# A change to a kernel

A Trainium2 kernel in raw Bass. Each change is traced through the code before it is run; then its result is given, and at the end why.

## The inputs

From the reference program:

~~~python
D_MODEL = 1024
BATCH = 1
SEQ = 512
DEPTH = 2
DEC_BATCH = 8
DEC_SEQ = 16
PAST_LEN = 1024
CHUNK = 64
A_HEADS = 16
A_HEAD_DIM = 64
A_WIDTH = A_HEADS * A_HEAD_DIM
A_DECAY_RANK = 64
A_ICLR_RANK = 64
A_GATE_RANK = 128
A_COLS = 3 * A_WIDTH + A_DECAY_RANK + A_ICLR_RANK + A_GATE_RANK
A_GN_EPS = 64e-5
B_HEADS = 4
B_KEY_DIM = 256
B_VAL_DIM = 512
B_QK_WIDTH = B_HEADS * B_KEY_DIM
B_V_WIDTH = B_HEADS * B_VAL_DIM
B_COLS = 2 * B_QK_WIDTH + 2 * B_V_WIDTH
GATE_COLS = 2 * D_MODEL
IN_COLS = A_COLS + B_COLS + GATE_COLS
FFN_HIDDEN = 4 * D_MODEL
ROPE_BASE = 10000.0
NORM_EPS = 1e-6
kernel_name = 'hybrid_rwkv7_retention_streaming_encoder_step'
_drawn_inputs = setup_inputs
def setup_inputs(seed: int = 0) -> dict:
    key = jax.random.key(seed)
    ks = jax.random.split(key, 32)
    f32 = jnp.float32
    def nrm(i, shape, scale):
        return jax.random.normal(ks[i], shape, f32) * scale
    return {
        'x_prompt': nrm(0, (BATCH, SEQ, D_MODEL), 1.0),
        'x_sample': nrm(1, (DEC_BATCH, DEC_SEQ, D_MODEL), 1.0),
        'state_shift': nrm(2, (DEPTH, DEC_BATCH, A_COLS), 1.0),
        'state_rwkv': nrm(3, (DEPTH, DEC_BATCH, A_HEADS, A_HEAD_DIM, A_HEAD_DIM), 0.3),
        'state_ret': nrm(4, (DEPTH, DEC_BATCH, B_HEADS, B_KEY_DIM, B_VAL_DIM), 0.3),
        'c_prompt': nrm(5, (BATCH, D_MODEL), 1.0),
        'c_sample': nrm(6, (DEC_BATCH, D_MODEL), 1.0),
        'ada_w': nrm(7, (DEPTH, D_MODEL, 6 * D_MODEL), 0.5 * D_MODEL ** -0.5),
        'ada_b': nrm(8, (DEPTH, 6 * D_MODEL), 0.02),
        'norm_pre': 1.0 + nrm(9, (DEPTH, 2, D_MODEL), 0.02),
        'norm_post': 1.0 + nrm(10, (DEPTH, 2, D_MODEL), 0.02),
        'w_in': nrm(11, (DEPTH, D_MODEL, IN_COLS), D_MODEL ** -0.5),
        'a_mu': jax.random.uniform(ks[12], (DEPTH, A_COLS), f32, 0.0, 1.0),
        'a_w0': jax.random.uniform(ks[13], (DEPTH, A_WIDTH), f32, -6.0, -1.0),
        'a_w2': nrm(14, (DEPTH, A_DECAY_RANK, A_WIDTH), 0.1),
        'a_a0': nrm(15, (DEPTH, A_WIDTH), 0.1),
        'a_a2': nrm(16, (DEPTH, A_ICLR_RANK, A_WIDTH), 0.5 * A_ICLR_RANK ** -0.5),
        'a_g2': nrm(17, (DEPTH, A_GATE_RANK, A_WIDTH), A_GATE_RANK ** -0.5),
        'a_kk': 0.85 + nrm(18, (DEPTH, A_WIDTH), 0.05),
        'a_ka': 1.0 + nrm(19, (DEPTH, A_WIDTH), 0.05),
        'a_rk': nrm(20, (DEPTH, A_HEADS, A_HEAD_DIM), 0.1),
        'a_ln_w': 1.0 + nrm(21, (DEPTH, A_WIDTH), 0.02),
        'a_ln_b': nrm(22, (DEPTH, A_WIDTH), 0.02),
        'w_branch_a': nrm(23, (DEPTH, A_WIDTH, D_MODEL), A_WIDTH ** -0.5),
        'w_branch_b': nrm(24, (DEPTH, B_V_WIDTH, D_MODEL), B_V_WIDTH ** -0.5),
        'w_out': nrm(25, (DEPTH, D_MODEL, D_MODEL), D_MODEL ** -0.5),
        'w_ffn_up': nrm(26, (DEPTH, D_MODEL, FFN_HIDDEN), D_MODEL ** -0.5),
        'w_ffn_down': nrm(27, (DEPTH, FFN_HIDDEN, D_MODEL), FFN_HIDDEN ** -0.5),
    }
def setup_inputs(seed=0):
    import zlib
    import numpy as np
    out = dict(_drawn_inputs(seed))
    spreads = {}
    factors = {'norm_post': 4.794, 'a_ln_w': 8.0, 'a_ln_b': 8.0}
    for name, (base, spread) in spreads.items():
        noise = np.random.default_rng([zlib.crc32(name.encode()), seed]).standard_normal(out[name].shape)
        drawn = base * np.exp(spread * noise) if base else spread * noise
        out[name] = __import__('jax').numpy.asarray(drawn.astype(out[name].dtype))
    for name, factor in factors.items():
        out[name] = (out[name] * factor).astype(out[name].dtype)
    return out
~~~

## The kernel

This version passes the check below. Parts that the changes do not touch are left out, as marked.

~~~python
import numpy as np
import concourse.bass as bass
from concourse import mybir
from contextlib import ExitStack
F32 = mybir.dt.float32
F32R = mybir.dt.float32r
ACT = mybir.ActivationFunctionType
ALU = mybir.AluOpType
D = 1024
DEPTH = 2
SEQ, DEC_B, DEC_T, PAST = 512, 8, 16, 1024
TOK = SEQ + DEC_B * DEC_T
HALF = TOK // 2
NBLK = TOK // 128
PB = SEQ // 128
KD = D // 128
# ... lines 17 to 19 left out
RH, RK, RV = 4, 256, 512
FFN = 4 * D
LEVELS = 7
S_LEVELS = 4
# ... lines 24 to 29 left out
C_LC = 896
C_HM = C_LC + 64 * LEVELS
# ... lines 32 to 44 left out
def shape_constants():
# ... lines 46 to 55 left out
    for lv in range(LEVELS - 1):
        m = 1 << lv
        low = (row // (2 * m) == col // (2 * m)) & (row // m % 2 == 1) & (col // m % 2 == 0)
        high = (row // (2 * m) == col // (2 * m)) & (row // m % 2 == 0) & (col // m % 2 == 1)
        at = C_LC if lv == 0 else C_LC + 64 + 64 * lv
        c[:, at:at + 64] = low | (row == col)
        if lv == 0:
            c[:, C_LC + 64:C_LC + 128] = high | (row == col)
# ... lines 64 to 98 left out
POINTS = {"in": 2, "v": 1, "s": 1, "y": 1, "x": 1, "t": 1, "z": 1, "lt": 0, "la": 2, "lb": 2, "lb6": 1, "uw": 1, "ca": 1, "cb": 1, "cb3": 3, "pre": 1, "pre1": 2, "pre2": 2, "post": 2, "end": 99}
# ... lines 100 to 106 left out
def jobs_of_layer():
    jobs = [("lora", 2, 8, "a"), ("rkv0", 3, 8, "a")]
    jobs += [(n, OWN_TILES[n] + 3 * (n[1].isdigit() and int(n[1]) < PAIRS - 1), 8, "a") for n in FILLS]
    jobs.append(("ba", 8, 8, "v"))
    for h in range(RH):
        jobs.append((f"bb{h}", 8, 4, "v"))
    jobs.append(("out", 8, 8, "v"))
    for f in range(8):
        jobs.append((f"up{f}", 4, 8, "a"))
        jobs.append((f"down{f}", 8, 4, "v"))
    return jobs
def number_jobs():
    start, freed_by, kt = {}, [], []
    for l in range(DEPTH):
        for name, n, k, by in jobs_of_layer():
            start[l, name] = len(freed_by)
            freed_by += [by] * n
            kt += [k] * n
    return start, freed_by, kt
def rw_groups(lv):
    return (0, 1, 2) if lv < S_LEVELS else (0, 1)
def group_blocks(g):
    return range(4 * g, min(4 * g + 4, 2 * NBLK))
TURNS = (("v", 4), ("v", 0), ("v", 1), ("v", 2), ("v", 3), ("k", 4, 0), ("k", 1, 2), ("k", 3))
STEPS = [(b, k) for b in (0, 1, 4, 5) for k in range(2)]
# ... lines 132 to 138 stand in the diff
    "ve_tr": [n for b in range(NBLK) for n in [f"s{2 * b}", f"s{2 * b + 1}"] + [f"e{b // 2}"] * (b % 2 or b == PB)],
    "ve_in": ["x0.0", "x0.1", "x0.2"] + [f"T{n}" for n in LEVEL_GROUPS],
    "ve_gn": ["yc", "var", "gr", "gm", "ya"],
    "ve_pr": ["sk", "kr", "rk", "kb", "bo", "ea", "ab"],
    "ve_ch": ["u0", "ss1", "u1", "ss2", "u2", "u4", "ss3", "um", "u3", "ss4", "snew"],
    "ac_tr": [f"t{b}" for b in range(NBLK)],
    "ac_in": ["z"] + [f"X{n}" for n in LEVEL_GROUPS] + ["uw"],
    "ac_gn": ["sq", "sd"],
    "ac_pr": ["sig0", "sig1", "sq", "nr", "ea", "exp"],
    "ac_ch": ["sT", "su", "y", "spo", "sout"],
    "pe_rt": [f"a{i}" for i in range(8)] + ["st0", "s0", "s1", "st1", "s2", "s3", "st2", "s4", "y0", "st3", "y1", "st4", "y2", "x0", "y3",
                                           "st5", "x1", "st6", "x2", "st7", "ys", "x3", "rs", "sp0", "sp1", "xs"],
    "ve_rt": ["ks", "st0", "p0", "p1", "st1", "p2", "p3", "st2", "p4", "st3", "r0", "r1", "st4", "r2", "m0", "r3", "st5", "m1", "lo0",
              "st6", "m2", "lo1", "st7", "m3", "lo2", "r4", "lo3", "m4", "lo4"],
    "ac_rt": [f"a{i}" for i in range(8)] + ["sd0", "sd1", "e0", "sd2", "e1", "sd3", "e2", "e3", "hi0", "hi1", "hi2", "sq4", "sd4", "e4", "sp0",
                                            "hi3", "sp1", "hi4"],
    "ve_ro": ["rope"],
}
ADA_N = 256
ADA_LAYER = 6 * D // ADA_N
ADA_FIRST = 2 * D // ADA_N
ADA_OUT = (0, 0, 2, 2, 2, 2, 2, 2)
ADA_POST, ADA_PRE = 4, 1
ADA_UP, ADA_DOWN = (0, 2, 2, 2, 2, 2, 2, 2), (0, 2, 2, 1, 1, 1, 1, 1)
ADA_AHEAD = ADA_FIRST + sum(ADA_OUT)
# ... lines 164 to 189 left out
def build(nc, io, outs, scratch):
    START, FREED_BY, KT = number_jobs()
    TILES = len(FREED_BY)
    PEV, VEV, ACV = marks_pe(), marks_ve(), marks_ac()
    def freed(g, by):
        return FREED_BY[:g].count(by)
    with ExitStack() as ctx:
# ... lines 197 to 203 left out
        c1 = sb("c1", NC1)
# ... lines 205 to 213 left out
        ps = ctx.enter_context(nc.psum_tensor("ps", [128, 8, 512], F32))
# ... lines 215 to 220 left out
        ident, bones, ones = c1[:, C_ID:C_ID + 128], c1[:, C_BD:C_BD + 128], c1[:, C_ONE:C_ONE + 128]
# ... lines 222 to 230 left out
        X, at = cut(0, KD * TOK, TOK)
# ... lines 232 to 247 left out
        def first_tile(n):
            at_ = KD * ADA_N * (n % 6)
            if n % 6 < 2:
                return acc[:, at_:at_ + KD * ADA_N]
# ... lines 252 to 270 left out
        SC = sc.rearrange("p (m w n) -> p m w n", w=4, n=128)
        LTI, BRT, AKT, KRT = (SC[:, :, w] for w in range(4))
        XX = AKT
# ... lines 274 to 277 left out
        XTF, at = cut(at, 2 * NBLK * 128, 128)
# ... lines 279 to 282 left out
        T1 = U.rearrange("p t (q n) -> p (t q) n", n=64)
# ... lines 284 to 319 left out
        ve_order, ac_order = sem("ve_order"), sem("ac_order")
        w_in = [sem("w_in0"), sem("w_in1")]
        hi_done, lo_done, mm_done = sem("hi_done"), sem("lo_done"), sem("mm_done")
        psum_read_a, psum_read_v = sem("psum_read_a"), sem("psum_read_v")
        tmp_used, relu_done, sq_done, up_sq = sem("tmp_used"), sem("relu_done"), sem("sq_done"), sem("up_sq")
        const_in, par_in, ada_in, x_in, ret_in, rw_in, lw_in, m_in, x_back = (
            sem("const_in"), sem("par_in"), [sem("ada_in0"), sem("ada_in1")], sem("x_in"), sem("ret_in"), sem("rw_in"),
            sem("lw_in"), [sem(f"m_in{t}") for t in range(KD)], sem("x_back"))
        sr_in = [sem(f"sr_in{i}") for i in range(3)]
        sr_out = [sem(f"sr_out{i}") for i in range(3)]
        ada_first, ct_zero = [sem(f"ada_first{n}") for n in range(ADA_FIRST)], sem("ct_zero")
        ada_used, ada_row, ada_turned = sem("ada_used"), sem("ada_row"), sem("ada_turned")
        z_out, qk_in, vg_in, sg_in = [sem("z_out0"), sem("z_out1")], sem("qk_in"), sem("vg_in"), sem("sg_in")
        x_out, m_out, rw_out, sh_out, y_out, kp_out = (
            sem("x_out"), sem("m_out"), sem("rw_out"), sem("sh_out"), sem("y_out"), sem("kp_out"))
        zero_done = sem("zero_done")
        def halves(a):
            return a.rearrange("p (h n) -> p h n", h=2)
        def five_blocks(b):
            return ps[:, b:b + 2, :].rearrange("p a n -> p (a n)")[:, 0:TOK]
        def token_sums(b):
            return ps[:, b, 448:448 + 2 * NBLK].rearrange("p (b q) -> p b q", q=2)
        def output_bank(j):
            return ps[:, 2 + 3 * (j % 2):5 + 3 * (j % 2), :].rearrange("p a (h n) -> p (a h) n", n=256)[:, 0:NBLK]
        token_rows = ps[:, 7, 384:384 + 2 * NBLK].rearrange("p (t q) -> p t q", q=2)
        def half(q):
# ... lines 346 to 351 stand in the diff
        up_v = io["w_ffn_up"].rearrange("l (k p) (c n) -> l c p k n", p=128, n=128)
        down_v = io["w_ffn_down"].rearrange("l (f k p) (c n) -> l f c p k n", p=128, k=4, n=128)
        ba_v = io["w_branch_a"].rearrange("l (k p) (c n) -> l c p k n", p=128, n=128)
        bb_v = io["w_branch_b"].rearrange("l (f k p) (c n) -> l f c p k n", p=128, k=4, n=128)
        out_v = io["w_out"].rearrange("l (k p) (c n) -> l c p k n", p=128, n=128)
        ada_v = io["ada_w"].rearrange("l (k p) (c n) -> l c p k n", p=128, n=ADA_N)
        def weight_of(l, name, i):
            if name == "lora":
                return w_in_v[l, 24 + i]
            if name == "rkv0":
                return w_in_v[l, 8 * i]
            if name == "ba":
                return ba_v[l, (i + KD - 2) % KD]
            if name == "out":
                return out_v[l, i]
            if name in FILLS:
                _, kind, i = filler(l, name)[i]
                if kind == "rkv":
                    return w_in_v[l, int(name[1]) + 1 + 8 * i]
                if i >= GATE0:
                    return w_in_v[l, 74 + i - GATE0]
                if i >= Z_ALL:
                    return w_in_v[l, 82 + i - Z_ALL]
                h, i = divmod(i, 12)
                base = 26 + 2 * h + i if i < 2 else 34 + 2 * h + i - 2 if i < 4 else 42 + 4 * h + i - 4 if i < 8 else 58 + 4 * h + i - 8
# ... lines 377 to 396 left out
        def part_of(l, name, emit, each=1):
            tiles_, units = units_in(name)
            at_ = [0]
            def point(where):
                count = POINTS[where if where in POINTS else where.rstrip("0123456789")] * each
                for _ in range(min(count, tiles_ * units - at_[0])):
                    emit(at_[0] // units, at_[0] % units)
                    at_[0] += 1
# ... lines 405 to 410 left out
        def wait_mark(eng, which, *key):
            s_, v_ = {"pe": (pe_mark, PEV), "ve": (ve_mark, VEV), "ac": (ac_mark, ACV)}[which]
            eng.wait_ge(s_, v_[key])
# ... lines 414 to 416 left out
        def _(sp):
# ... lines 418 to 439 left out
            sp.dma_start(c1[:], io["const1"]).then_inc(const_in, 16)
# ... lines 441 to 454 left out
        def _(po):
# ... lines 456 to 461 left out
            for l in range(DEPTH):
# ... lines 463 to 469 left out
                for r0, nm, col in rows:
                    src = io[nm][l]
                    src = src.rearrange("a b -> (a b)") if len(src.shape) == 2 else src
                    n = src.shape[0] // 128
                    po.dma_start(PR[r0:r0 + n, col:col + 128], src.rearrange("(t n) -> t n", n=128)).then_inc(par_in, 16)
# ... lines 475 to 485 left out
                po.dma_start(scratch["x"], X).then_inc(x_out, 16)
                wait_mark(po, "ve", l, "h0.3")
                po.wait_ge(x_out, 16 * (l + 1))
                po.memset(XTF, 0.0).then_inc(zero_done, 1)
                for p in range(PAIRS):
                    n = PAIRS * l + p
                    po.wait_ge(rw_out, 96 * n)
                    for e in range(2):
                        for q in range(2):
                            po.dma_start(SN[half(e), :, half(q)], io["state_rwkv"][l, e:DEC_B:2, 2 * p + q].rearrange("b v k -> v b k")).then_inc(rw_in, 16)
                    wait_stage(po, "ac_ch", n, "sout")
                    for q in range(2):
                        for e in range(2):
                            po.dma_start(outs[6][l, e:DEC_B:2, 2 * p + q].rearrange("b v k -> v b k"), SN[half(e), :, half(q)]).then_inc(rw_out, 16)
                        po.dma_start(outs[3][l, 0, 2 * p + q], SPO[0:64, half(q)]).then_inc(rw_out, 16)
# ... lines 501 to 503 left out
                def queries_and_keys(h):
                    po.dma_start(QK, scratch["z"][12 * h:12 * h + 4].rearrange("t p n -> p t n")).then_inc(qk_in, 16)
                    for a, src, n in HEAD_CONSTS:
                        po.dma_start(C2[:, 2 * TOK + a:2 * TOK + a + n], io["const2"][:, src + n * h:src + n * (h + 1)]).then_inc(ret_in, 16)
# ... lines 508 to 564 left out
                po.dma_start(X, scratch["x"]).then_inc(x_back, 16)
# ... lines 566 to 579 left out
            for j in range(4):
                wait_mark(po, "ac", DEPTH - 1, f"o.{j}")
                cols = slice(256 * j, 256 * j + 256)
# ... lines 583 to 587 left out
        def _(pe):
# ... lines 589 to 593 left out
            def mm(out, lhsT, rhs, start=True, stop=True):
                return pe.matmul(out, lhsT, rhs, start=start, stop=stop, skip_group_check=True)
            def tr(out, in_):
                n = in_.shape[0]
                return pe.transpose(out, in_, c1[0:n, C_ID:C_ID + n])
# ... lines 599 to 606 left out
            def ada_turn():
                m = to_turn.pop()
                pe.wait_ge(ada_row, m + 1)
                for j in range(2):
                    t = 2 * (m % ADA_LAYER) + j
                    last = mm(ps[:, turned_bank(m), NSTREAM * t:NSTREAM * t + NSTREAM], ROW[:, m % 2, 128 * j:128 * j + 128], c1[:, C_SEL:C_SEL + NSTREAM])
# ... lines 613 to 630 left out
            def gemm(l, name, parts=(), beside=None):
# ... lines 632 to 657 left out
                def tile(g, i, s):
# ... lines 659 to 663 left out
                    elif behind:
# ... lines 665 to 676 left out
            def channel_sums(mat, src, n, bank):
                for hf in range(2):
                    for i in range(n):
                        last = mm(ps[:, bank + hf, 0:HALF], mat, src[:, i, HALF * hf:HALF * hf + HALF], i == 0, i == n - 1)
# ... lines 681 to 686 left out
            def head_sums(src):
                for b in range(NBLK):
                    last = mm(token_rows[:, b], src[:, block_of(b)], c1[:, C_HM:C_HM + 2])
# ... lines 690 to 711 left out
            def prepare(l, p):
                n, ch = PAIRS * l + p, block_of(p)
                lora2 = lambda bank, q, hf: mm(ps[:, bank, 0:HALF], lw[half(q), ch], ZL[half(q), 0, HALF * hf:HALF * hf + HALF])
                if p:
                    wait_stage(pe, "ac_in", n - 1, "z")
# ... lines 717 to 735 left out
            def group_norm(l, p):
                n = PAIRS * l + p
                yield
                if p < PAIRS - 1:
                    wait_stage(pe, "ac_in", n + 1, "z")
# ... lines 741 to 757 left out
            def flat(bank, c, n):
                return ps[:, bank + c // 512, c % 512:c % 512 + n]
# ... lines 760 to 767 left out
            def rwkv(l, p):
# ... lines 769 to 774 left out
                for b in range(NBLK):
                    if b >= 2:
                        W("ac_tr", f"t{b - 2}")
                    elif b == 0 and p:
                        wait_stage(pe, "ac_ch", n - 1, "y")
                    for j, src in enumerate((kk, ic, k_b, v_b)):
                        last = tr(ps[:, 6 + b % 2, block_of(j)], src[:, block_of(b)])
                    M(last, "pe_tr", f"t{b}")
                    bank = 2 if b % 2 else 4
                    if b >= 2:
                        W("ve_tr", f"s{2 * b - 3}")
                    elif p and b == 0:
                        wait_stage(pe, "ve_ch", n - 1, "snew")
                    elif p:
                        wait_stage(pe, "ac_ch", n - 1, "spo")
                        wait_stage(pe, "ac_ch", n - 1, "sout")
                    for w, src in enumerate((ic, k_b)):
                        for q in range(2):
                            last = mm(ps[:, bank + q, 256 * w:256 * w + 256], src[half(q), block_of(b)], KR2[p % 2][half(q), :, block_of(b)])
                    M(last, "pe_tr", f"s{b}")
                    point(f"t{b}" if b < PB else "z")
                W("ac_tr", f"t{PB}")
                W("ve_tr", f"s{2 * NBLK - 1}")
                for m in range(2 * NBLK):
                    last = mm(flat(5, 64 * m, 64), AKT[:, m], TOKB[:, 4 * (m // 2) + 3, half(m % 2)])
                M(last, "pe_in", "z")
                point("z")
                next(side, None)
                for g in range(3):
                    W("ve_tr", f"e{g}")
                    for m in group_blocks(g):
                        for d in range(2):
                            last = mm(ps[half(d), 2 + g, 64 * (m % 4):64 * (m % 4) + 64], LTI[half(d), m, half(d)], ident[half(d), half(d)])
# ... lines 808 to 842 stand in the diff
                W("ac_in", f"X{S_LEVELS - 1}.2")
                for g in (0, 1):
                    W("ac_in", f"X{LEVELS - 1}.{g}")
                for m in range(2 * NBLK):
                    b, q = m // 2, m % 2
                    mm(ps[:, 2 + q, 64 * b:64 * b + 64], XTF[:, m], Z_[:, m], b == 0, True)
                for m in range(2, 2 * NBLK):
                    b, q = m // 2, m % 2
                    last = mm(ps[half(q), 4, block_of(b)] if b < PB else ps[half(q), 7, 0:128], TOKB[:, 4 * b, half(q)], XTF[:, m])
                M(last, "pe_in", "uw")
                point("uw")
                next(side, None)
                W("ac_in", "uw")
                for c in range(PB):
                    if c:
                        W("ve_ch", f"ss{c}")
                        for q in range(2):
                            last = mm(ps[:, 2 + q, 64 * c:64 * c + 64], WT[half(q), c], SS[half(q), :], False, True)
                        M(last, "pe_ch", f"u{c}")
                        if c == 2:
                            W("ac_ch", "su")
                            for q in range(2):
                                last = mm(ps[:, 2 + q, 64 * PB:64 * PB + 64], SU[half(q), :], ident[half(q), half(q)], False, True)
                            M(last, "pe_ch", "us")
                        for q in range(2):
                            mm(ps[half(q), 7, block_of(c)], SS[half(q), :], r_b[half(q), block_of(c)], False, False)
                    for q in range(2):
                        mm(ps[half(q), 4, 0:64], TOKB[:, 4 * c + 2, half(q)], TOKB[:, 4 * c + 3, half(q)], True, False)
                    for q in range(2):
                        mm(ps[half(q), 7, block_of(c)], TOKB[:, 4 * c + 3, half(q)], KRT[:, 2 * c + q], c == 0, False)
# ... lines 873 to 875 left out
                    for q in range(2):
                        last = mm(ps[half(q), 4, 0:64], TOKB[:, 4 * c + 1, half(q)], U[:, c, half(q)], False, True)
                    M(last, "pe_ch", f"new{c}")
                    for q in range(2):
                        last = mm(ps[half(q), 7, block_of(c)], U[:, c, half(q)], BRT[:, 2 * c + q], False, True)
# ... lines 881 to 889 left out
                    if c == 1:
                        W("ac_ch", "sT")
                        for b in range(DEC_B):
                            for q in range(2):
                                last = mm(ps[half(q), 6, 32 * b:32 * b + 32], STS[half(q), b // 2, b % 2], WRS[half(q), b // 4, b % 4], b == 0, True)
                        M(last, "pe_ch", "su")
                    if c == 3:
                        sample = ps[:, 6, 0:256].rearrange("p (b n) -> p b n", n=2 * DEC_T)[:, :, DEC_T:2 * DEC_T]
                        W("ve_ch", "um")
                        for q in range(2):
                            mm(sample[half(q)], TOKB[:, 4 * PB + 3, half(q)], KRT[:, 2 * PB + q], False, False)
                        for q in range(2):
                            last = mm(sample[half(q)], U[:, PB, half(q)], BRT[:, 2 * PB + q], False, True)
# ... lines 903 to 905 left out
                        for w, src in ((1, UM), (2, VM)):
                            for q in range(2):
                                for r in range(4):
                                    rows = slice(32 * r, 32 * r + 32)
                                    last = mm(ps[half(q), 2 + r, 0:128], TOKB[rows, 4 * PB + w, half(q)], src[rows, q], w == 1, w == 2)
# ... lines 911 to 921 left out
            def retention(l, h):
# ... lines 923 to 926 left out
                def bank(u):
                    return 5 + u % 3
                def step(j):
# ... lines 930 to 943 left out
                    for s in range(2):
                        b = b0 + 2 * s
                        rows = slice(32 * (b // 2), 32 * (b // 2) + 32)
                        last = mm(ps[:, 2 + s, :], KSP[rows, b % 2, 128 * k:128 * k + 128], VT[rows, PB])
                    M(last, f"st{j}")
                def scores(b):
                    m = SEQ - 128 * b if b < PB else 128
                    for j in range(2):
                        last = mm(ps[:, bank(8 + b), 0:m], QK[:, 2 + j, block_of(b)], QK[:, j, 128 * b:128 * b + m], j == 0, j == 1)
                    M(last, f"s{b}")
                def values(b):
                    at_ = 0
                    for j in range(b + 1):
                        c = at_ + 128 * (b - j)
                        last = mm(ps[:, bank((13, 14, 15, 17)[b]), :], PT[:, c:c + 128], VT[:, j], j == 0, j == b)
                        at_ += SEQ - 128 * j
                    M(last, f"y{b}")
                def turn_back(b, u):
                    for v in range(4):
                        last = tr(ps[:, bank(u), block_of(v)], YT[:, b % 3, block_of(v)])
                    M(last, f"x{b}" if b < PB else "xs")
                def prompt_state(k, u):
                    for b in range(PB):
                        last = mm(ps[:, bank(u), :], KP[:, b, 128 * k:128 * k + 128], VT[:, b], b == 0, b == PB - 1)
# ... lines 968 to 971 left out
                for i, (what, *blocks) in enumerate(TURNS):
                    if i >= 3:
                        W("ac_rt", f"a{i - 3}")
                    elif h and i == 2:
                        wait_stage(pe, "ve_rt", n - 1, "m4")
                    elif h:
# ... lines 978 to 981 left out
                    for b in blocks:
                        for j in range(4 if what == "v" else 2):
                            last = tr(ps[:, bank(i), 128 * c:128 * c + 128], (VY[:, j] if what == "v" else QK[:, 2 + j])[:, block_of(b)])
# ... lines 985 to 1034 left out
                for half_ in range(2):
                    for v in range(2):
                        last = mm(ps[half(v), 4, 256 * half_:256 * half_ + 256], PT[:, 1280 + 64 * half_:1280 + 64 * half_ + 64],
# ... lines 1038 to 1044 left out
                M(mm(ps[:, 2, 0:2], c1[:, C_PM:C_PM + 128], RQ[:, PB:PB + 2]), "rs")
# ... lines 1046 to 1053 left out
            def spread_root(l, name, tag, bank):
                wait_mark(pe, "ve", l, "rs" + tag)
                for b in range(NBLK):
                    last = tr(five_blocks(bank)[:, block_of(b)], RT[:, b, 0:1].to_broadcast([128, 128]))
# ... lines 1058 to 1084 left out
            for l in range(DEPTH):
                if l == 0:
# ... lines 1087 to 1094 left out
                    for b in range(NBLK):
                        if b == 4:
                            wait_mark(pe, "ac", l, "x0")
# ... lines 1098 to 1125 left out
                gemm(l, "out", [(l, f"ms{j}") for j in range(4)], (lambda i: ada(ADA_OUT[i])) if l == 0 else None)
# ... lines 1127 to 1152 left out
            for j in range(4):
# ... lines 1154 to 1156 left out
                for b in range(NBLK):
                    for k in range(2):
                        last = tr(output_bank(j)[:, b, 128 * k:128 * k + 128], X[:, 2 * j + k, block_of(b)])
                mark(last, DEPTH - 1, f"o.{j}")
        @block.scalar
        def _(ac):
            mark_n, order_n = [0], [0]
            def do(out, in_, f=ACT.Copy, **kw):
                order_n[0] += 1
                ac.activation(out, in_, f, **kw).then_inc(ac_order, 1)
                ac.wait_ge(ac_order, order_n[0])
# ... lines 1168 to 1185 left out
            def modulation(first, end):
                ac.wait_ge(ada_turned, end)
                t0, t1_ = (2 * (m % ADA_LAYER) for m in (first, end - 1))
                cols = slice(NSTREAM * t0, NSTREAM * (t1_ + 2))
                do(mod[:, cols], ps[:, turned_bank(first), cols])
            def gemm(l, name, beside=None):
                g0, n, kt = START[l, name], *next((j[1], j[2]) for j in jobs_of_layer() if j[0] == name)
                t0 = 32 * l + (4 * int(name[2:]) if name[:2] == "up" else 0)
                def tile(g, i, s):
                    par_ = i % 2 if isinstance(i, int) else (s - g0) % 2
                    if FREED_BY[g0] == "a":
                        ac.wait_ge(mm_done, g + 1)
                        src = two_banks(2 * s)
                        if name == "lora":
                            ac.activation(halves(ZL[:, i]), src, ACT.Copy).then_inc(psum_read_a, 1)
                        elif name.startswith("rkv"):
                            ac.activation(halves(RAW[:, i]), src, ACT.Copy).then_inc(psum_read_a, 1)
                        else:
                            if i + t0 >= 2:
                                ac.wait_ge(tmp_used, i + t0 - 1)
                            ac.activation(halves(TM[:, par_]), src, ACT.Relu).then_inc(psum_read_a, 1)
# ... lines 1207 to 1250 left out
            def squares(l, tag, ready=None):
                for j in range(4):
                    two = slice(2 * j, 2 * j + 2)
                    if ready:
                        ready(j)
                    do(S1[:, two], X[:, two], ACT.Square)
# ... lines 1257 to 1295 left out
            def prepare(l, p):
                n = PAIRS * l + p
                col = lambda c: par[:, c + p:c + p + 1]
                lo_, hi_ = slice(0, HALF), slice(HALF, TOK)
# ... lines 1300 to 1348 left out
                if p:
                    yield from group_norm(l, p - 1)
                else:
                    for _ in range(8):
                        yield
                if p < PAIRS - 1:
                    yield from prepare(l, p + 1)
            def rwkv(l, p):
                n = PAIRS * l + p
                W = lambda stage, name: wait_stage(ac, stage, n, name)
                M = lambda stage, name: done(stage, n, name)
                point, side = evictions_of(l, f"f{p}"), beside_of(l, p)
                for b in range(NBLK):
                    W("pe_tr", f"t{b}")
                    do(TOKB[:, 4 * b:4 * b + 4], ps[:, 6 + b % 2, :].rearrange("p (t n) -> p t n", n=128))
                    M("ac_tr", f"t{b}")
                    point(f"t{b}" if b < PB else "z")
                W("pe_in", "z")
                do(Z_.rearrange("p m n -> p (m n)"), five_blocks(5))
                M("ac_in", "z")
                point("z")
                next(side, None)
                point("lt")
                next(side, None)
                for lv in range(1, LEVELS):
# ... lines 1374 to 1392 stand in the diff
                W("pe_in", "uw")
                by_stream = lambda a: a.rearrange("p (m b t) -> p m b t", m=2, t=DEC_T)
                do(WT[:, 1:PB], ps[:, 4, 128:512].rearrange("p (t n) -> p t n", n=128))
                do(WRS[:, :, :, 0:DEC_T], by_stream(ps[:, 7, 0:128]))
                do(WRS[:, :, :, DEC_T:2 * DEC_T], by_stream(RR[:, p % 2, SEQ:TOK]))
                M("ac_in", "uw")
                point("uw")
                next(side, None)
                for c in range(PB):
                    point(f"ca{c}")
                    next(side, None)
                    if c == 0:
                        W("pe_ch", "sT")
                        for e in range(2):
                            do(STS[:, 2 * e:2 * e + 2], ps[:, 5 + e, 0:256].rearrange("p (m e v) -> p m e v", e=2, v=64))
                        M("ac_ch", "sT")
                    if c == 1:
                        W("pe_ch", "su")
                        do(SU.rearrange("p (b t) -> p b t", t=DEC_T), ps[:, 6, 0:256].rearrange("p (b n) -> p b n", n=2 * DEC_T)[:, :, 0:DEC_T])
                        M("ac_ch", "su")
                    if c == 3:
                        W("pe_ch", "y")
                        if p:
                            wait_stage(ac, "ve_gn", n - 1, "ya")
                            ac.wait_ge(ya_lo, PAIRS * l + min(p, 4))
# ... lines 1418 to 1433 left out
            def retention(l, h):
# ... lines 1435 to 1439 left out
                def bank(u):
# ... lines 1441 to 1446 left out
                def root(b, u):
# ... lines 1448 to 1450 left out
                    do(YT[:, b % 3], bank(u), ACT.Square, accum_out=RQ[:, b:b + 1])
                    do(RQ[:, b:b + 1], RQ[:, b:b + 1], ACT.Sqrt, scale=1.0 / RV, bias=c1[:, C_EPS:C_EPS + 1])
                    M(f"sd{b}")
                def scaled(b, u):
                    W("ve_rt", f"r{b}")
                    if b == 3:
                        W("pe_rt", "x0")
                    do(YT[:, b % 3], bank(u), scale=RQ[:, b:b + 1])
# ... lines 1459 to 1463 left out
                for i, (what, *blocks) in enumerate(TURNS):
# ... lines 1465 to 1469 left out
                    if what == "v":
                        do(VT[:, blocks[0]], bank(i))
                    else:
                        for j, b in enumerate(blocks):
                            src = bank(i)[:, RK * j:RK * j + RK]
                            if b == PB:
                                do(KPS, src)
                            else:
                                do(KP[:, b], src, scale=H_KP[:, b:b + 1])
# ... lines 1479 to 1520 left out
                do(RQ[:, PB:PB + 2], ps[:, 2, 0:2], ACT.Sqrt, scale=1.0 / RV, bias=c1[:, C_EPS:C_EPS + 1])
# ... lines 1522 to 1528 left out
                do(YT[:, 2], bank(21))
# ... lines 1530 to 1534 left out
                do(YT[:, 0], bank(22))
# ... lines 1536 to 1541 left out
            for l in range(DEPTH):
                if l == 0:
# ... lines 1544 to 1553 left out
                    for b in range(NBLK):
                        wait_mark(ac, "pe", l, f"x{b}")
                        do(X[:, :, 128 * b:128 * b + 128], ps[:, 2 * (b % 4):2 * (b % 4) + 2, :].rearrange("p a (t n) -> p (a t) n", n=128))
# ... lines 1557 to 1643 left out
        def _(ve):
# ... lines 1645 to 1650 left out
            ts = lambda o, a, s1, s2, o0, o1=ALU.bypass: after(ve.tensor_scalar(o, a, s1, s2, o0, o1) if s2 is not None else ve.tensor_scalar(o, a, s1, None, o0))
# ... lines 1652 to 1667 left out
            def gemm(l, name, beside=None):
# ... lines 1669 to 1672 left out
                def tile(g, i, s):
                    par_ = i % 2 if isinstance(i, int) else (s - g0) % 2
                    src = two_banks(2 * s)
                    if name[:2] in ("bb", "ou", "do"):
                        ve.wait_ge(mm_done, g + 1)
                        dst = halves((ACC if name[0] == "b" else S1)[:, i])
                        if name[-1] == "0" or name == "out":
                            ve.tensor_copy(dst, src).then_inc(psum_read_v, 1)
                        else:
                            ve.wait_ge(psum_read_v, i + (freed(g0, "v") - 7))
                            ve.tensor_tensor(dst, src, dst, ADD).then_inc(psum_read_v, 1)
                    elif name[:2] == "up":
# ... lines 1685 to 1706 left out
            def inverse_root(l, tag, pe_name, bank):
                wait_mark(ve, "pe", l, pe_name)
                ts(RT, token_sums(bank), 1.0 / D, EPS, MUL_, ADD)
# ... lines 1710 to 1718 left out
            def of_stream(w):
                return w[:, :, 1:NSTREAM, None].to_broadcast([128, 2, DEC_B, DEC_T])
            ALL_SCALES = tuple((2 * w + post, 24 * w + 8 + 8 * post, (P_POST if post else P_PRE) + 8 * w, post) for w in range(2) for post in range(2))
            def modulated(l, name, tiles_, scales):
                wait_mark(ve, "ac", l, name)
                a, b = tiles_
                tt(MOD[:, a:b], MOD[:, a:b], par[:, P_ADA + a:P_ADA + b, None].to_broadcast([128, b - a, NSTREAM]), ADD)
                for which, t, g, post in scales:
                    gain = par[:, g:g + 8, None].to_broadcast([128, KD, NSTREAM])
# ... lines 1728 to 1731 left out
            def pre_norm(l, tag, w, pe_name, before=None):
# ... lines 1733 to 1737 left out
                for j in range(5):
                    if j < 4:
                        two = slice(2 * j, 2 * j + 2)
                        tt(S1[:, two], X[:, two], RS[:, None, :].to_broadcast([128, 2, TOK]), MUL_)
# ... lines 1742 to 1744 left out
                    if j:
                        wait_mark(ve, "ac", l, f"hi{tag}.{j - 1}")
                        two = slice(2 * j - 2, 2 * j)
                        tt(H[1][:, two], S1[:, two], H[0][:, two].bitcast(F32), SUB)
                        mark(l, f"h{tag}.{j - 1}")
            def post_norm(l, tag, w, pe_name, done):
                inverse_root(l, tag, pe_name, 1)
                wait_mark(ve, "pe", l, pe_name + "b")
                for j in range(4):
                    two = slice(2 * j, 2 * j + 2)
                    tt(S1[:, two], S1[:, two], five_blocks(0)[:, None, :].to_broadcast([128, 2, TOK]), MUL_)
                    for t in (2 * j, 2 * j + 1):
                        stt(X[:, t, 0:SEQ], S1[:, t, 0:SEQ], MUL[:, 2 * w + 1, t, 0:1], X[:, t, 0:SEQ], MUL_, ADD)
                    tt(by_stream(S1[:, two]), by_stream(S1[:, two]), of_stream(MUL[:, 2 * w + 1, two]), MUL_)
                    tt(by_stream(X[:, two]), by_stream(X[:, two]), by_stream(S1[:, two]), ADD)
# ... lines 1760 to 1773 left out
            def widen(out, rows):
                after(ve.tensor_copy(out.rearrange("p (b q n) -> p b q n", b=NBLK, q=2), rows[:, :, :, None].to_broadcast([128, NBLK, 2, 64])))
# ... lines 1776 to 1785 left out
            def prepare(l, p):
# ... lines 1787 to 1800 left out
                after(ve.tensor_tensor_scan(cu, c1[:, C_RM:C_RM + TOK], lam, 0.0, MUL_, ADD))
# ... lines 1802 to 1817 left out
                tt(cp, cp, MID[:, :, None].to_broadcast([128, PB, 128]), SUB)
# ... lines 1819 to 1880 left out
            def rwkv(l, p):
                n = PAIRS * l + p
                W = lambda stage, name: wait_stage(ve, stage, n, name)
                M = lambda stage, name: done(stage, n, name)
                point, side = low_parts_of(l, f"f{p}"), beside_of(l, p)
                for b in range(NBLK):
                    bank = 2 if b % 2 else 4
                    W("pe_tr", f"s{b}")
                    masks = c1[:, C_SU:C_SU + 512].rearrange("p (t s n) -> p t s n", t=2, n=128)[:, :, int(b == PB)]
                    for q in range(2):
                        m = 2 * b + q
                        tt(SC[:, m].rearrange("p (w t) n -> p w t n", t=2), ps[:, bank + q, :].rearrange("p (w t n) -> p w t n", w=2, n=128),
                           masks[:, None, :, :].to_broadcast([128, 2, 2, 128]), MUL_)
                        M("ve_tr", f"s{m}")
                    if b % 2 or b == PB:
                        g = b // 2
                        ms = slice(4 * g, 2 * b + 2)
                        tt(LTI[:, ms], LTI[:, ms], ident[:, None, :].to_broadcast([128, 2 * b + 2 - 4 * g, 128]), ADD)
                        M("ve_tr", f"e{g}")
                    point(f"t{b}" if b < PB else "z")
                point("z")
                next(side, None)
                for g in range(3):
                    k = 2 if g == 2 else 4
                    ms = slice(4 * g, 4 * g + k)
# ... lines 1906 to 1912 stand in the diff
                    M("ve_in", f"x0.{g}")
                point("lt")
                next(side, None)
                for lv in range(1, LEVELS):
                    for g in rw_groups(lv):
                        W("pe_in", f"T{lv}.{g}")
                        k = 2 if g == 2 else 4
                        src = ps[:, 2 + g, 0:64 * k].rearrange("p (t n) -> p t n", n=64)
                        if lv == LEVELS - 1:
                            after(ve.tensor_copy(T1[64:128, 4 * g:4 * g + k], src[64:128]))
                        else:
                            c = C_LC + 64 + 64 * lv
                            tt(T1[:, 4 * g:4 * g + k], src, c1[:, None, c:c + 64].to_broadcast([128, k, 64]), MUL_)
                        M("ve_in", f"T{lv}.{g}")
                    point(f"la{lv}")
                    next(side, None)
                    point(f"lb{lv}")
                    next(side, None)
                point("uw")
                next(side, None)
                parity = c1[:, None, C_EP:C_EP + 2, None].to_broadcast([128, 2, 2, 64])
                by_parity = lambda a: a.rearrange("p q (e v) -> p q e v", v=64)
                both = lambda a: a.rearrange("p (q v) -> p q v", v=64)[:, :, None, :].to_broadcast([128, 2, 2, 64])
                def take(c):
                    after(ve.tensor_copy(U[:, c].rearrange("p (q v) -> p q v", v=64), ps[:, 2:4, 64 * c:64 * c + 64]))
                    M("ve_ch", f"u{c}")
                F = FP[:, p % 2]
                W("pe_in", "uw")
# ... lines 1941 to 1969 left out
                tt(TNS, TNS, PCS[:, p % 2].rearrange("p (m e) -> p m e", e=2)[:, :, :, None].to_broadcast([128, 4, 2, 64]), MUL_)
                M("ve_ch", "snew")
                point("end")
            def rope(l, h):
# ... lines 1974 to 1976 left out
                for j in (0, 2):
                    for hf in range(2):
                        sl = slice(HALF * hf, HALF * hf + HALF)
# ... lines 1980 to 1991 left out
                for e in range(2):
                    for k in range(2):
                        tt(QDP[:, k, e:DEC_B:2, DEC_T * e:DEC_T * e + DEC_T], QK[:, k, SEQ:TOK].rearrange("p (b t) -> p b t", t=DEC_T)[:, e:DEC_B:2],
                           H_QD[:, None, :].to_broadcast([128, 4, DEC_T]), MUL_)
                done("ve_ro", n, "rope")
                yield
            def sums_of(l, name, each):
                g0, units = START[l, name], units_in(name)[1]
                def beside(i, q):
# ... lines 2001 to 2004 left out
                    if q == units - 1:
# ... lines 2006 to 2012 left out
                        elif name == "bb0":
# ... lines 2014 to 2021 left out
            def retention(l, h, own_turning):
# ... lines 2023 to 2029 left out
                def bank(u):
# ... lines 2031 to 2036 left out
                def masked(b):
                    W("pe_rt", f"s{b}")
                    m = SEQ - 128 * b if b < PB else 128
                    at_ = sum(SEQ - 128 * j for j in range(b))
                    tt(PT[:, at_:at_ + m], bank(8 + b)[:, 0:m], H_MW[:, 0:m] if b < PB else H_MS, MUL_)
# ... lines 2042 to 2047 left out
                def gated(b, u):
# ... lines 2049 to 2051 left out
                    tt(SG[:, :, block_of(b)], bank(u).rearrange("p (t n) -> p t n", n=128), SG[:, :, block_of(b)], MUL_)
# ... lines 2053 to 2118 left out
                for i in range(2):
                    spread = lambda a: a[:, :, SEQ + 64 * i:SEQ + 64 * i + 64].rearrange("p (v c) n -> p c v n", c=2)
                    tt(spread(SG), bank(23)[:, 256 * i:256 * i + 256].rearrange("p (c v n) -> p c v n", c=2, v=2), spread(SG), MUL_)
# ... lines 2122 to 2127 left out
            for l in range(DEPTH):
# ... lines 2129 to 2179 left out
                def low_part(j):
                    wait_mark(ve, "ac", l, f"mh{j}")
                    tt(H[1][:, 2 * j:2 * j + 2], ACC[:, 2 * j:2 * j + 2], H[0][:, 2 * j:2 * j + 2].bitcast(F32), SUB)
                    mark(l, f"ms{j}")
# ... lines 2184 to 2217 left out
def program(nc, shapes):
    io = {n: nc.dram_tensor(f"in_{n}_dram", s, F32, kind="ExternalInput").ap() for n, s in shapes.items()}
# ... lines 2220 to 2232 left out
~~~

## The check

Each version is built for the chip and then run in the instruction-level simulator with its race detector on. The run must end, and the outputs must be finite and agree with the reference within bounds. A version can fail by a data race, a semaphore race, a deadlock, NaN or inf, wrong values, a read of memory that it has not written, or a refusal by the build. The simulator fills memory that was never written with NaN and refuses most reads of bytes that still belong to an earlier tile. The race detector takes semaphore waits and drains, with what follows from them, as order. Queue order serves between TensorE's matmuls and transposes, except in the row-tile case below; on another engine it does not order a compute instruction's write after an earlier compute instruction's read, whatever the distance. It also counts as data races, when nothing orders them, two engines on one PSUM bank and 32-partition quadrant, reads included; two matmuls from different row tiles of one tiling mode into one bank and quadrant; and two Pool instructions in which different Q7 cores both read or both write the same 16 partitions, the cores being counted from each operand's start partition. A wait on an engine's compute instruction covers its earlier compute instructions. Most reads of SBUF or PSUM bytes last written under another tensor's name are refused, padding included.

## Change 1, to the kernel above

~~~diff
--- before.py
+++ after.py
@@ -132,7 +132,7 @@
 LEVEL_GROUPS = [f"{lv}.{g}" for lv in range(1, LEVELS) for g in rw_groups(lv)]
 STAGES = {
     "pe_tr": [f"{w}{b}" for b in range(NBLK) for w in "ts"],
-    "pe_in": ["z", "lt0", "lt1", "lt2"] + [f"{w}{lv}.{g}" for lv in range(1, LEVELS) for w in "TX" for g in rw_groups(lv)] + ["uw"],
+    "pe_in": ["z", "lt0", "lt1", "lt2"] + [f"{w}{lv}.{g}" for lv in range(1, LEVELS) for w in "TX" for g in rw_groups(lv) if w == "T" or g < 2] + ["uw"],
     "pe_gn": ["gn1", "rows", "over", "gate"],
     "pe_pr": ["wi0", "wi1", "ss", "kb", "bs"],
     "pe_ch": ["new0", "sT", "u1", "new1", "su", "u2", "us", "new2", "u3", "new3", "y", "snew", "spo", "sout"],
@@ -346,6 +346,12 @@
             return slice(64 * q, 64 * q + 64)
         def block_of(b):
             return slice(128 * b, 128 * b + 128)
+        def side_of(m, d):
+            return half(1 - d) if m // 4 == 1 else half(d)
+        def level_products(g, k):
+            if g != 1:
+                return ps[:, 2 + g, 0:128 * k].rearrange("p (t w n) -> p t w n", w=2, n=64)
+            return ps[:, 3:5, :].rearrange("p a n -> p (a n)")[:, 0:1024].rearrange("p (w t n) -> p t w n", w=4, n=64)[:, :, 0::3]
         def two_banks(b):
             return ps[:, b:b + 2, 0:HALF]
         w_in_v = io["w_in"].rearrange("l (k p) (c n) -> l c p k n", p=128, n=128)
@@ -808,35 +814,65 @@
                     M(last, "pe_in", f"lt{g}")
                 point("lt")
                 next(side, None)
+                def product_t(m, d):
+                    to = slice(64 * (m % 4), 64 * (m % 4) + 64)
+                    return mm(ps[side_of(m, d), 2 + m // 4, to], LTI[half(d), m, half(d)], XX[half(d), m, 0:64])
+                def product_x(m, d):
+                    s_, at_ = side_of(m, d), 64 * (m % 4) if m // 4 == 1 else 128 * (m % 4)
+                    return mm(ps[half(d), 2 + m // 4, at_:at_ + 64], XX[s_, m, 64:128], T1[s_, m])
+                def product_xt(m, d):
+                    s_ = side_of(m, d)
+                    bank, at_ = (4, 256 + 64 * (m % 4)) if m // 4 == 1 else (2 + m // 4, 128 * (m % 4) + 64)
+                    return mm(ps[s_, bank, at_:at_ + 64], T1[s_, m], XX[s_, m, 64:128])
+                def in_fours(lv, what, products):
+                    ends = {}
+                    for i in range(4):
+                        for of, g, ds in products:
+                            for d in ds:
+                                ends[g] = of(4 * g + i, d)
+                            if i == 3 and of is products[-1][0]:
+                                M(ends[g], "pe_in", f"{what}{lv}.{g}")
                 for lv in range(1, LEVELS):
-                    for g in rw_groups(lv):
-                        if lv == 1:
-                            W("ve_in", f"x0.{g}")
-                        else:
+                    if lv == LEVELS - 1:
+                        for g in rw_groups(lv):
                             W("ac_in", f"X{lv - 1}.{g}")
-                        for m in group_blocks(g):
-                            to = slice(64 * (m % 4), 64 * (m % 4) + 64)
-                            if lv == LEVELS - 1:
-                                last = mm(ps[64:128, 2 + g, to], LTI[0:64, m, 64:128], XX[0:64, m, 0:64])
-                                continue
-                            for d in range(2):
-                                last = mm(ps[half(d), 2 + g, to], LTI[half(d), m, half(d)], XX[half(d), m, 0:64])
-                        M(last, "pe_in", f"T{lv}.{g}")
+                            for m in group_blocks(g):
+                                last = mm(ps[64:128, 2 + g, 64 * (m % 4):64 * (m % 4) + 64], LTI[0:64, m, 64:128], XX[0:64, m, 0:64])
+                            M(last, "pe_in", f"T{lv}.{g}")
+                    else:
+                        for g in rw_groups(lv):
+                            if lv == 1:
+                                W("ve_in", f"x0.{g}")
+                            else:
+                                W("ac_in", f"X{lv - 1}.{g}")
+                            if g == 1:
+                                in_fours(lv, "T", ((product_t, 0, (0, 1)), (product_t, 1, (0, 1))))
+                            elif g == 2:
+                                for m in group_blocks(2):
+                                    for d in range(2):
+                                        last = product_t(m, d)
+                                M(last, "pe_in", f"T{lv}.2")
                     point(f"la{lv}")
                     next(side, None)
-                    for g in rw_groups(lv):
-                        W("ve_in", f"T{lv}.{g}")
-                        for m in group_blocks(g):
-                            at_ = 128 * (m % 4)
-                            if lv == LEVELS - 1:
+                    if lv == LEVELS - 1:
+                        for g in rw_groups(lv):
+                            W("ve_in", f"T{lv}.{g}")
+                            for m in group_blocks(g):
                                 last = mm(ps[0:64, 2 + g, 64 * (m % 4):64 * (m % 4) + 64], T1[64:128, m], XTF[64:128, m, 64:128])
-                                continue
-                            ends = g == 2 and lv == S_LEVELS - 1
-                            for d in range(0 if ends else 1 if lv == LEVELS - 2 else 2):
-                                mm(ps[half(d), 2 + g, at_:at_ + 64], XX[half(d), m, 64:128], T1[half(d), m])
-                            for d in range(2):
-                                last = mm(ps[half(d), 2 + g, at_ + 64:at_ + 128], T1[half(d), m], XX[half(d), m, 64:128])
-                        M(last, "pe_in", f"X{lv}.{g}")
+                            M(last, "pe_in", f"X{lv}.{g}")
+                    else:
+                        W("ve_in", f"T{lv}.0")
+                        W("ve_in", f"T{lv}.1")
+                        ds = (0,) if lv == LEVELS - 2 else (0, 1)
+                        if 2 in rw_groups(lv):
+                            W("ve_in", f"T{lv}.2")
+                            for m in group_blocks(2):
+                                for d in range(2 if lv < S_LEVELS - 1 else 0):
+                                    product_x(m, d)
+                                for d in range(2):
+                                    product_xt(m, d)
+                        ds = (0,) if lv == LEVELS - 2 else (0, 1)
+                        in_fours(lv, "X", ((product_x, 0, ds), (product_x, 1, ds), (product_xt, 0, (0, 1)), (product_xt, 1, (0, 1))))
                     point(f"lb{lv}")
                     next(side, None)
                 W("ac_in", "z")
@@ -1374,19 +1410,19 @@
                     point(f"la{lv}")
                     next(side, None)
                     for g in rw_groups(lv):
-                        W("pe_in", f"X{lv}.{g}")
+                        W("pe_in", f"X{lv}.{min(g, 1)}")
                         ms = slice(4 * g, 2 * NBLK if g == 2 else 4 * g + 4)
                         k = 2 if g == 2 else 4
-                        src = ps[:, 2 + g, 0:128 * k].rearrange("p (t n) -> p t n", n=128)
+                        src = level_products(g, k)
                         if lv == LEVELS - 1:
                             do(XTF[0:64, ms, 64:128], ps[0:64, 2 + g, 0:64 * k].rearrange("p (t n) -> p t n", n=64))
                         elif lv == LEVELS - 2 or g == 2 and lv == S_LEVELS - 1:
                             if g != 2:
-                                do(XX[0:64, ms, 0:64], src[0:64, :, 0:64])
+                                do(XX[0:64, ms, 0:64], src[0:64, :, 0])
                             for d in range(2):
-                                do(XTF[half(d), ms, half(d)], src[half(d), :, 64:128])
+                                do(XTF[half(d), ms, half(d)], src[side_of(4 * g, d), :, 1])
                         else:
-                            do(XX[:, ms], src)
+                            do(XX[:, ms].rearrange("p t (w n) -> p t w n", w=2), src)
                         M("ac_in", f"X{lv}.{g}")
                     point(f"lb{lv}")
                     next(side, None)
@@ -1906,7 +1942,7 @@
                     if g == 0:
                         W("pe_in", "z")
                     for d in range(2):
-                        tt(XX[half(d), ms, 64:128], LTI[half(d), ms, half(d)], c1[half(d), None, C_LC + 64:C_LC + 128].to_broadcast([64, k, 64]), MUL_)
+                        tt(XX[side_of(4 * g, d), ms, 64:128], LTI[half(d), ms, half(d)], c1[half(d), None, C_LC + 64:C_LC + 128].to_broadcast([64, k, 64]), MUL_)
                     W("pe_in", f"lt{g}")
                     tt(XX[:, ms, 0:64], ps[:, 2 + g, 0:64 * k].rearrange("p (t n) -> p t n", n=64),
                        c1[:, None, C_LC:C_LC + 64].to_broadcast([128, k, 64]), MUL_)
~~~

### Trace

1. The hunks in order.
- `STAGES["pe_in"]`: the marks `X{lv}.2` are dropped.
- New helpers: `side_of(m, d)` swaps the halves for m = 4..7; `level_products` gives the PSUM view of the X products, banks 3 and 4 for g = 1.
- PE level loop: `product_t`, `product_x`, `product_xt`; groups 0 and 1 interleaved by `in_fours`; group 2's X products moved in front, unmarked; group 1's transposed product moved to bank 4, columns 256..511.
- ACT level loop: waits on `X{lv}.{min(g, 1)}`, reads through `level_products` and `side_of`.
- DVE setup: `XX[.., 64:128]` is written at `side_of(4 * g, d)`.

2. Do the marks match the stage list? T phase: `products[-1][0]` is `product_t`, so at i = 3 both entries mark, giving T.0, T.1, then `T{lv}.2` for lv 1..3. X phase: only the two `product_xt` entries mark, giving X.0, X.1. Level 6 marks .0 and .1. This is the order of the new list. The `W("ac_in", f"X{lv - 1}.{g}")` waits use `ac_in`, which keeps its `.2` names. The counts agree.

3. Is ACT's read of group 2 still covered? It waits on `X{lv}.1`; group 2's products are issued before `in_fours`. The Trainium skill's page "TensorE: Matmul & The Clock Gate" states that matmuls start and end in program order, so that mark covers them.

4. Row tiles and bank × quadrant in the T phase. `half(0)` is partitions 0..63, `half(1)` is 64..127. The row tile is where the operands start, here `half(d)`.
- g = 0: bank 2, rows d, output half d.
- g = 1: bank 3, rows d, output half 1 − d.
- g = 2: bank 4, rows d, output half d.
Within the phase each (bank, half) has one row tile.

5. The X phase.
- g = 0: `product_x` and `product_xt` both have rows d, bank 2, half d.
- g = 1, `product_x`: rows `s_` = half(1 − d), output `ps[half(d), 3]`. Bank 3 half 0 gets rows 1 and half 1 gets rows 0, the same pairing as step 4.
- g = 1, `product_xt`: rows `s_`, output `ps[s_, 4, 256 + 64*(m % 4)]`; rows equal the output half.
- g = 2: m = 8, 9; `product_x` at bank 4 columns 0 and 128, `product_xt` at 64 and 192; rows equal the output half; columns 0..255.
Bank 4 thus takes one row tile per half, on disjoint columns. All these matmuls have start and stop set and none accumulates, so clearing the bank's bits loses nothing.

6. Changes of row tile between phases. The `lt{g}` matmuls write bank 3 half d from rows d; level 1's T writes it from rows 1 − d. `W("ve_in", "x0.1")` precedes them, and DVE marks `x0.1` after `W("pe_in", "lt1")`: ordered. Level 6's T writes `ps[64:128, 2 + g]` from rows 0; for g = 0 level 5 used rows 1 there, and `W("ac_in", "X5.0")` follows PE's `X5.0`, which comes after every bank 2 matmul. Level 6's X writes `ps[0:64, 2 + g]` from rows 1 behind `ve_in T6.g`. Each change has a semaphore chain.

7. Two engines on bank 4, X phase. PE writes it after `W("ve_in", T.2)` for lv 1..3, so DVE's read of T is over. ACT reads bank 4 for g = 1 and g = 2 only after `pe_in X{lv}.1`, the last matmul of the phase. ACT's g = 0 read of bank 2 after `X.0` overlaps only the bank 4 writes of m = 7. Next level: `product_t` for g = 2 writes bank 4 after `ac_in X{lv-1}.2`, which follows ACT's g = 1 read as well. DVE's read of `T{lv}.2` follows that.

8. Levels 4 and 5, where `rw_groups` is (0, 1). ACT at level 3 reads bank 4 twice: g = 1 (columns 256..511), then g = 2: `do(XTF[half(d), ms, half(d)], src[side_of(4 * g, d), :, 1])` with `src = ps[:, 4, 0:256]`, both halves, then marks `ac_in X3.2`. The next PE write to bank 4 is now level 4's `product_xt(4, 0)`, into `ps[64:128, 4, 256:320]`. What does PE wait on between?
- T phase of level 4: `W("ac_in", "X3.0")`, `W("ac_in", "X3.1")`.
- X phase: `W("ve_in", "T4.0")`, `W("ve_in", "T4.1")`; the `2 in rw_groups(lv)` branch is skipped.
- DVE's T4 marks follow `pe_in T4.g`, which follow only `ac_in X3.1`.
ACT's g = 2 reads come after its `X3.1` mark. The wait `W("ac_in", f"X{S_LEVELS - 1}.2")` stands after the whole level loop; before the change nothing wrote bank 4 at levels 4..6, so that place sufficed. The printed lines give no order between ACT's level 3 read of bank 4 and PE's level 4 write to it.

9. Could `point` or `side` close it? Between level 3's end and level 4's X phase PE runs `point("lb3")`, `next(side)`, `point("la4")`, `next(side)`. On ACT, `point("lb3")`, its side step and `point("la4")` all come after the `X3.2` mark. ACT's evictions increment `psum_read_a`, and `POINTS` gives two units to each of "lb" and "la". If a PE filler tile at `la4` waits for a slot freed at ACT's `lb3`, or a side step waits for an ACT mark issued there, the order follows. The PE filler tile waits and the side bodies are left out, so this cannot be confirmed. It would have to hold for every pair p and both layers, and `point` emits nothing once `tiles_ * units` is spent.

10. The other levels close: level 5's bank 4 write follows `ac_in X4.1`, ACT's last bank 4 read of level 4. The `uw` matmuls into bank 4 follow `X3.2` and `X6.g`.

11. The view for g = 1. 1024 columns as (w = 4, t = 4, n = 64); `0::3` keeps w = 0 (bank 3, columns 0..255) and w = 3 (flat 768..1023, bank 4 columns 256..511). These are the targets of step 5. Shape [128, 4, 2, 64] matches the rearranged `XX[:, ms]`, three free dims.

12. Values for g = 1. `T1` for block d sits at half 1 − d. The level mask is applied over all 128 partitions with 64 columns, as one pattern in `row` and `col`; their definition is left out. `XX[.., 64:128]` of block d sits at half 1 − d from the DVE setup and stays there through ACT's whole-partition copy. `product_x` returns X to half d, where `product_t` reads it. At level 5 ACT maps `src[side_of(4, d), :, 1]` back to `XTF[half(d)]`, and `src[0:64, :, 0]` was written by `ds = (0,)`. The layout is consistent.

13. Operand legality. The DVE setup has both SBUF inputs at `half(d)`; only the output moves, 64 partitions from 0 to 64 or back. The ACT copy shifts likewise. The Trainium skill's page "VectorE: DVE Perf Modes" names the start-partition check for SBUF inputs only, which match here. For an output at another start partition the Trainium skill does not say.

14. Weighing. Marks, values and row tiles close. The open item is step 8: ACT's read of bank 4 for group 2 at level 3 against PE's `product_xt` write at level 4, two engines on one bank and quadrant with no printed wait between them. The detector judges order, not timing, so it should report this on any schedule unless the left-out filler or side waits cover it in every pair. A build refusal of the shifted outputs is possible but unsupported by anything printed. The forecast is a data race on PSUM bank 4, at level 4 of the first pair that lacks such a chain.

Verdict before the run: it fails with a data race (chance of passing: 36 in 100).

### Result

The version failed with a data race.

~~~text
PsumBankConflict: PSUM bank conflict (core 0): PE WRITE(ps) and the earlier Activation READ(ps) both use PSUM bank 4, partitions 64-95, and nothing orders them: the earlier instruction is Activation instruction #89 and engine PE is only synchronized with Activation instructions through #87.
Prior Instruction I-31563 : ACT Activation wait:S[ac_order]>=62 out=[dt.float32@scr_set+1326420:[[20508, 64], [128, 2], [1, 64]]] in=[dt.float32@ps_set+264256:[[4096, 64], [128, 2], [1, 64]], 0, 1, 0] func=ActivationFunctionType.Copy  update:S[ac_order]++1
Current Instruction I-3611 :  PE Matmult out=[dt.float32@ps_set+264448:[[4096, 64], [1, 64]]] in=[dt.float32@scr_set+1322580:[[20508, 64], [1, 64]], dt.float32@scr_set+1330580:[[20508, 64], [1, 64]]] start_tensor_calc=True stop_tensor_calc=True tile_size=(64, 64) tile_position=(64, 64) 
~~~

## Trying a fix

Step 8 found it. ACT #89 is the d = 1 copy of X3.2, reading bank 4 from column 64; PE's write at column 256 is level 4's product_xt(4, 0). PE is synchronized only through #87, X3.1. It needs X3.2 before level 4's X products.

~~~diff
--- before.py
+++ after.py
@@ -865,4 +865,6 @@
                         W("ve_in", f"T{lv}.1")
                         ds = (0,) if lv == LEVELS - 2 else (0, 1)
+                        if lv == S_LEVELS:
+                            W("ac_in", f"X{S_LEVELS - 1}.2")
                         if 2 in rw_groups(lv):
                             W("ve_in", f"T{lv}.2")
~~~

PE now waits for both group 2 copies of level 3 before its first level 4 write to bank 4, in every pair and layer. ACT reaches X3.2 after pe_in X3.1, which PE has already marked, so no cycle arises. No mark or space total changes. Levels 5 and 6 and uw are already ordered by later ACT marks. What remains is a hidden fault in left-out side or filler work, or in the shifted values. Chance of passing: 85 in 100.

The patched version passed the check.

The run confirms that the added wait closes the reported pair and that no further fault shows in the check; the patched version was not run on a chip. The patch cures the fault and keeps the whole change. Level 4's `product_x(0, d)`, `product_x(4, d)` and `product_xt(0, d)`, which do not write bank 4, now also wait for `X3.2`. The printed lines show no second place to mend.

## Why change 1 failed

The deciding rule is in the Trainium skill's page "PSUM — Partial Sum Buffer": two engines must not use one bank and 32-partition quadrant together, even on disjoint columns. Before the change only group 2 used bank 4 in the level loop, and levels 4..6 skip it, so the wait after the loop sufficed. By that page an overlap on a chip raises a collision error and the reader mostly gets wrong data; whether the two overlap in time there is not run.

The trace in hindsight. Step 8 decided it, and it holds: it named both accesses and the missing wait. Step 9 rested on left-out filler and side lines; the message settles it, since no such line gave PE an order after that read. Step 12 rested on the left-out `row` and `col`, and step 13 left the shifted output partitions open; the patched version keeps those lines, so they build and give correct values in the simulator. The last sentence of step 13 goes too far: the page that it cites does treat the output's start quadrant, in that a Vector instruction whose output starts in another quadrant than the last output into that memory waits for the earlier Vector instructions.

To carry over. When a change moves a matmul output into a PSUM bank that another group also uses, list the reads and writes of that bank by other engines on the same 32-partition quadrants, and check that each is ordered before or after the new write, above all at the first loop trip where that group's branch and its waits drop out.
